# Attention-times-value product split over both PSUM partition halves, with the two partial sums joined on ScalarE and VectorE

A Trainium2 kernel in raw Bass, reviewed for correctness before it was run.

## The reference

~~~python
import math
import jax, jax.numpy as jnp
from jax import lax
import numpy as np
D_MODEL = 1024
BATCH = 1
SEQ = 1024
DEPTH = 2
N_META = 16
BLK = 128
PAD_LEAD = BLK - N_META
D_MIX = 2 * D_MODEL
N_MIXERS = 4
D_GROUP = D_MIX // N_MIXERS
HEAD_DIM = 64
N_HG = D_GROUP // HEAD_DIM
FOX_HEADS = N_HG
MLA_HEADS = N_HG
MLA_NOPE = HEAD_DIM
MLA_ROPE = 32
MLA_V = HEAD_DIM
MLA_Q_RANK = D_MODEL // 4
MLA_KV_RANK = D_MODEL // 8
DSA_HEADS = N_HG
DSA_KV = 2
IDX_HEADS = 8
IDX_DIM = 64
TOPK_MAX = 256
SWA_HEADS = N_HG
SWA_KV = 2
WINDOW = 128
REL_BUCKETS = 32
REL_MAX_DIST = 128
ROPE_BASE = 10000.0
LN_EPS = 1e-5
RMS_EPS = 1e-6
NEG = -1e30
ALPHA = (2 * DEPTH) ** 0.25
BETA = (8 * DEPTH) ** -0.25
IN_COLS = (
    ('a_q', FOX_HEADS * HEAD_DIM), ('a_k', FOX_HEADS * HEAD_DIM), ('a_v', FOX_HEADS * HEAD_DIM),
    ('a_f', FOX_HEADS), ('a_g', D_GROUP),
    ('b_cq', MLA_Q_RANK), ('b_ckv', MLA_KV_RANK), ('b_kr', MLA_ROPE), ('b_g', D_GROUP),
    ('c_q', DSA_HEADS * HEAD_DIM), ('c_k', DSA_KV * HEAD_DIM), ('c_v', DSA_KV * HEAD_DIM),
    ('c_iq', IDX_HEADS * IDX_DIM), ('c_ik', IDX_DIM), ('c_iw', IDX_HEADS), ('c_g', D_GROUP),
    ('d_q', SWA_HEADS * HEAD_DIM), ('d_k', SWA_KV * HEAD_DIM), ('d_v', SWA_KV * HEAD_DIM), ('d_g', D_GROUP),
)
VALUE_COLS = ('a_v', 'c_v', 'd_v')
D_IN = sum(s for _, s in IN_COLS)
kernel_name = 'hymba_fox_mla_dsa_swa_deepnorm'
def split_cols(h):
    out = {}
    off = 0
    for name, size in IN_COLS:
        out[name] = h[..., off:off + size]
        off += size
    return out
def layer_norm(x, g, b):
    xf = x.astype(jnp.float32)
    mu = jnp.mean(xf, axis=-1, keepdims=True)
    var = jnp.mean(jnp.square(xf - mu), axis=-1, keepdims=True)
    y = (xf - mu) * lax.rsqrt(var + LN_EPS) * g.astype(jnp.float32) + b.astype(jnp.float32)
    return y.astype(x.dtype)
def rms_norm(x, g):
    xf = x.astype(jnp.float32)
    y = xf * lax.rsqrt(jnp.mean(jnp.square(xf), axis=-1, keepdims=True) + RMS_EPS) * g.astype(jnp.float32)
    return y.astype(x.dtype)
def rope(x, pos):
    half = x.shape[-1] // 2
    freqs = ROPE_BASE ** (-jnp.arange(half, dtype=jnp.float32) / half)
    ang = pos.astype(jnp.float32)[:, None] * freqs[None, :]
    cos = jnp.cos(ang)[:, None, :]
    sin = jnp.sin(ang)[:, None, :]
    x1 = x[..., :half].astype(jnp.float32)
    x2 = x[..., half:].astype(jnp.float32)
    return jnp.concatenate([x1 * cos - x2 * sin, x1 * sin + x2 * cos], axis=-1).astype(x.dtype)
def t5_bucket(dist):
    n = jnp.maximum(dist, 0)
    max_exact = REL_BUCKETS // 2
    nf = jnp.maximum(n, 1).astype(jnp.float32)
    large = max_exact + (jnp.log(nf / max_exact) / math.log(REL_MAX_DIST / max_exact)
                         * (REL_BUCKETS - max_exact)).astype(jnp.int32)
    large = jnp.minimum(large, REL_BUCKETS - 1)
    return jnp.where(n < max_exact, n, large)
def causal_dense_attention(q, k, v, key_valid, scale, decay=None):
    B, P, H, _ = q.shape
    dv = v.shape[-1]
    nb = P // BLK
    kpos = jnp.arange(P)
    def one_block(i):
        start = i * BLK
        qb = lax.dynamic_slice_in_dim(q, start, BLK, axis=1)
        tpos = start + jnp.arange(BLK)
        logits = jnp.einsum('bqhd,bkhd->bhqk', qb, k, preferred_element_type=jnp.float32) * scale
        if decay is not None:
            cq = lax.dynamic_slice_in_dim(decay, start, BLK, axis=2)
            logits = logits + cq[..., None] - decay[:, :, None, :]
        mask = (kpos[None, :] <= tpos[:, None]) & key_valid[None, :]
        probs = jax.nn.softmax(jnp.where(mask, logits, NEG), axis=-1)
        return jnp.einsum('bhqk,bkhd->bqhd', probs.astype(v.dtype), v)
    out = lax.map(one_block, jnp.arange(nb))
    return jnp.transpose(out, (1, 0, 2, 3, 4)).reshape(B, P, H * dv)
def mla_attention(c_q, c_kv, k_rope, g_q, g_kv, w_uq, w_ukv, pos, key_valid):
    B, P, _ = c_q.shape
    q = (rms_norm(c_q, g_q) @ w_uq).reshape(B, P, MLA_HEADS, MLA_NOPE + MLA_ROPE)
    q = jnp.concatenate([q[..., :MLA_NOPE], rope(q[..., MLA_NOPE:], pos)], axis=-1)
    kv = (rms_norm(c_kv, g_kv) @ w_ukv).reshape(B, P, MLA_HEADS, MLA_NOPE + MLA_V)
    k_pe = jnp.broadcast_to(rope(k_rope[:, :, None, :], pos), (B, P, MLA_HEADS, MLA_ROPE))
    k = jnp.concatenate([kv[..., :MLA_NOPE], k_pe], axis=-1)
    v = kv[..., MLA_NOPE:]
    return causal_dense_attention(q, k, v, key_valid, (MLA_NOPE + MLA_ROPE) ** -0.5)
def dsa_sparse_attention(q, k, v, iq, ik, iw, key_valid, rel_bias_c, top_k):
    B, P, G, R, d = q.shape
    nb = P // BLK
    kpos = jnp.arange(P)
    gather = jax.vmap(lambda arr, idx: arr[idx])
    def one_block(i):
        start = i * BLK
        tpos = start + jnp.arange(BLK)
        qb = lax.dynamic_slice_in_dim(q, start, BLK, axis=1)
        iqb = lax.dynamic_slice_in_dim(iq, start, BLK, axis=1)
        iwb = lax.dynamic_slice_in_dim(iw, start, BLK, axis=1)
        s = jnp.einsum('bqhd,bkd->bqhk', iqb, ik, preferred_element_type=jnp.float32) * IDX_DIM ** -0.5
        score = jnp.einsum('bqhk,bqh->bqk', jax.nn.relu(s), iwb.astype(jnp.float32)) * IDX_HEADS ** -0.5
        adm = (kpos[None, :] <= tpos[:, None]) & key_valid[None, :]
        score = jnp.where(adm[None], score, NEG)
        _, idx = lax.top_k(score, top_k)
        k_sel = gather(k, idx)
        v_sel = gather(v, idx)
        logits = jnp.einsum('bqgrd,bqkgd->bgrqk', qb, k_sel, preferred_element_type=jnp.float32) * d ** -0.5
        bias = rel_bias_c[t5_bucket(tpos[None, :, None] - idx)].astype(jnp.float32)
        bias = bias.reshape(B, BLK, top_k, G, R).transpose(0, 3, 4, 1, 2)
        sel_ok = (idx <= tpos[None, :, None]) & key_valid[idx]
        logits = jnp.where(sel_ok[:, None, None], logits + bias, NEG)
        probs = jax.nn.softmax(logits, axis=-1)
        return jnp.einsum('bgrqk,bqkgd->bqgrd', probs.astype(v.dtype), v_sel)
    out = lax.map(one_block, jnp.arange(nb))
    return jnp.transpose(out, (1, 0, 2, 3, 4, 5)).reshape(B, P, G * R * d)
def sliding_window_sink_attention(q, k, v, key_valid, rel_bias_d, sinks):
    B, P, G, R, d = q.shape
    nb = P // BLK
    qb = q.reshape(B, nb, BLK, G, R, d)
    kb = k.reshape(B, nb, BLK, G, d)
    vb = v.reshape(B, nb, BLK, G, d)
    zero = jnp.zeros_like(kb[:, :1])
    kk = jnp.concatenate([jnp.concatenate([zero, kb[:, :-1]], axis=1), kb], axis=2)
    vv = jnp.concatenate([jnp.concatenate([zero, vb[:, :-1]], axis=1), vb], axis=2)
    qi = jnp.arange(BLK)
    kj = jnp.arange(2 * BLK)
    dist = BLK + qi[:, None] - kj[None, :]
    kabs = (jnp.arange(nb)[:, None] - 1) * BLK + kj[None, :]
    kval = (kabs >= 0) & key_valid[jnp.clip(kabs, 0, P - 1)]
    mask = ((dist >= 0) & (dist < WINDOW))[None] & kval[:, None, :]
    bias = rel_bias_d[t5_bucket(dist)].astype(jnp.float32)
    bias = bias.reshape(BLK, 2 * BLK, G, R).transpose(2, 3, 0, 1)
    logits = jnp.einsum('bnqgrd,bnkgd->bngrqk', qb, kk, preferred_element_type=jnp.float32) * d ** -0.5 + bias
    logits = jnp.where(mask[None, :, None, None], logits, NEG)
    sink = sinks.astype(jnp.float32).reshape(G, R)[None, None, :, :, None, None]
    m = jnp.maximum(jnp.max(logits, axis=-1, keepdims=True), sink)
    e = jnp.exp(logits - m)
    probs = e / (jnp.sum(e, axis=-1, keepdims=True) + jnp.exp(sink - m))
    out = jnp.einsum('bngrqk,bnkgd->bnqgrd', probs.astype(v.dtype), vv)
    return out.reshape(B, P, G * R * d)
def hybrid_layer(x, pos, key_valid, rel_bias, top_k, w_in, b_f, g_q, g_kv, w_uq, w_ukv, sinks, w_out, ln_g, ln_b):
    B, P, _ = x.shape
    h = split_cols(x @ w_in)
    qa = h['a_q'].reshape(B, P, FOX_HEADS, HEAD_DIM)
    ka = h['a_k'].reshape(B, P, FOX_HEADS, HEAD_DIM)
    va = h['a_v'].reshape(B, P, FOX_HEADS, HEAD_DIM)
    logf = jax.nn.log_sigmoid(h['a_f'].astype(jnp.float32) + b_f.astype(jnp.float32))
    decay = jnp.transpose(jnp.cumsum(logf, axis=1), (0, 2, 1))
    out_a = causal_dense_attention(qa, ka, va, key_valid, HEAD_DIM ** -0.5, decay)
    out_b = mla_attention(h['b_cq'], h['b_ckv'], h['b_kr'], g_q, g_kv, w_uq, w_ukv, pos, key_valid)
    rc = DSA_HEADS // DSA_KV
    out_c = dsa_sparse_attention(
        h['c_q'].reshape(B, P, DSA_KV, rc, HEAD_DIM),
        h['c_k'].reshape(B, P, DSA_KV, HEAD_DIM),
        h['c_v'].reshape(B, P, DSA_KV, HEAD_DIM),
        h['c_iq'].reshape(B, P, IDX_HEADS, IDX_DIM), h['c_ik'], h['c_iw'],
        key_valid, rel_bias[:, :DSA_HEADS], top_k)
    rd = SWA_HEADS // SWA_KV
    out_d = sliding_window_sink_attention(
        h['d_q'].reshape(B, P, SWA_KV, rd, HEAD_DIM),
        h['d_k'].reshape(B, P, SWA_KV, HEAD_DIM),
        h['d_v'].reshape(B, P, SWA_KV, HEAD_DIM),
        key_valid, rel_bias[:, DSA_HEADS:], sinks)
    mixed = jnp.concatenate([
        out_a * jax.nn.silu(h['a_g']), out_b * jax.nn.silu(h['b_g']),
        out_c * jax.nn.silu(h['c_g']), out_d * jax.nn.silu(h['d_g'])], axis=-1)
    y = mixed @ w_out
    return layer_norm(ALPHA * x + y, ln_g, ln_b)
def setup_inputs(seed: int = 0) -> dict:
    key = jax.random.key(seed)
    ks = jax.random.split(key, 16)
    f32 = jnp.float32
    col_scale = jnp.asarray(np.concatenate(
        [np.full((s,), BETA if name in VALUE_COLS else 1.0, dtype=np.float32) for name, s in IN_COLS]))
    ukv_scale = jnp.concatenate([jnp.ones((MLA_HEADS, MLA_NOPE), f32),
                                 jnp.full((MLA_HEADS, MLA_V), BETA, f32)], axis=-1).reshape(-1)
    return {
        'x': jax.random.normal(ks[0], (BATCH, SEQ, D_MODEL), f32),
        'meta_tokens': jax.random.normal(ks[1], (N_META, D_MODEL), f32),
        'ln0_g': 1.0 + 0.02 * jax.random.normal(ks[2], (D_MODEL,), f32),
        'ln0_b': 0.02 * jax.random.normal(ks[3], (D_MODEL,), f32),
        'rel_bias': 0.5 * jax.random.normal(ks[4], (REL_BUCKETS, DSA_HEADS + SWA_HEADS), f32),
        'w_in': jax.random.normal(ks[5], (DEPTH, D_MODEL, D_IN), f32) * D_MODEL ** -0.5 * col_scale,
        'b_f': 1.0 + 0.1 * jax.random.normal(ks[6], (DEPTH, FOX_HEADS), f32),
        'mla_gq': 1.0 + 0.02 * jax.random.normal(ks[7], (DEPTH, MLA_Q_RANK), f32),
        'mla_gkv': 1.0 + 0.02 * jax.random.normal(ks[8], (DEPTH, MLA_KV_RANK), f32),
        'w_uq': jax.random.normal(ks[9], (DEPTH, MLA_Q_RANK, MLA_HEADS * (MLA_NOPE + MLA_ROPE)), f32) * MLA_Q_RANK ** -0.5,
        'w_ukv': jax.random.normal(ks[10], (DEPTH, MLA_KV_RANK, MLA_HEADS * (MLA_NOPE + MLA_V)), f32) * MLA_KV_RANK ** -0.5 * ukv_scale,
        'sinks': 0.5 * jax.random.normal(ks[11], (DEPTH, SWA_HEADS), f32),
        'w_out': jax.random.normal(ks[12], (DEPTH, D_MIX, D_MODEL), f32) * D_MIX ** -0.5 * BETA,
        'ln_g': 1.0 + 0.02 * jax.random.normal(ks[13], (DEPTH, D_MODEL), f32),
        'ln_b': 0.02 * jax.random.normal(ks[14], (DEPTH, D_MODEL), f32),
    }
def reference(x, meta_tokens, ln0_g, ln0_b, rel_bias, w_in, b_f, mla_gq, mla_gkv, w_uq, w_ukv, sinks, w_out, ln_g, ln_b):
    B, S, D = x.shape
    lead = jnp.concatenate([jnp.zeros((B, PAD_LEAD, D), x.dtype),
                            jnp.broadcast_to(meta_tokens[None].astype(x.dtype), (B, N_META, D))], axis=1)
    h = jnp.concatenate([lead, x], axis=1)
    P = h.shape[1]
    pos = jnp.arange(P) - PAD_LEAD
    key_valid = pos >= 0
    top_k = min(TOPK_MAX, S // 4)
    h = layer_norm(h, ln0_g, ln0_b)
    for l in range(DEPTH):
        h = hybrid_layer(h, pos, key_valid, rel_bias, top_k, w_in[l], b_f[l], mla_gq[l], mla_gkv[l],
                         w_uq[l], w_ukv[l], sinks[l], w_out[l], ln_g[l], ln_b[l])
    return h[:, BLK:]
_drawn_inputs = setup_inputs
def setup_inputs(seed=0):
    import zlib
    import numpy as np
    out = dict(_drawn_inputs(seed))
    spreads = {}
    factors = {'meta_tokens': 8.0,
     'ln0_g': 2.778,
     'ln0_b': 2.973,
     'rel_bias': 8.0,
     'b_f': 8.0,
     'mla_gq': 8.0,
     'mla_gkv': 8.0,
     'w_uq': 6.925,
     'w_ukv': 4.798,
     'sinks': 8.0}
    for name, (base, spread) in spreads.items():
        noise = np.random.default_rng([zlib.crc32(name.encode()), seed]).standard_normal(out[name].shape)
        drawn = base * np.exp(spread * noise) if base else spread * noise
        out[name] = __import__('jax').numpy.asarray(drawn.astype(out[name].dtype))
    for name, factor in factors.items():
        out[name] = (out[name] * factor).astype(out[name].dtype)
    return out
~~~

## The kernel before

This version passed the check below.

Parts that the change does not touch are left out, as marked.

~~~python
from contextlib import ExitStack
import concourse.bass as bass
from concourse import mybir
F32 = mybir.dt.float32
F32R = mybir.dt.float32r
BF16 = mybir.dt.bfloat16
ALU = mybir.AluOpType
ACT = mybir.ActivationFunctionType
AX = mybir.AxisListType
D_MODEL, SEQ, DEPTH = 1024, 1024, 2
N_META, BLK = 16, 128
PAD = BLK - N_META
NB = SEQ // BLK + 1
NPAD = NB * BLK
NTOK = NPAD - PAD
KT = D_MODEL // BLK
HD, NH = 64, 8
ROPE = 32
Q_RANK, KV_RANK = 256, 128
TOPK = 256
ALPHA = (2 * DEPTH) ** 0.25
LN_EPS, RMS_EPS = 1e-5, 1e-6
NEG = -1e30
TAKEN = -3e38
A_SCALE = HD ** -0.5
B_SCALE = (HD + ROPE) ** -0.5
IW_SCALE = NH ** -0.5
CHUNKS = [(0, 348), (348, 348), (696, 344)]
LAG = 2
ORDER = [8, 7, 0, 4, 3, 2, 1, 6, 5]
BANK = {8: 0, 7: 0, 0: 2, 4: 2, 3: 0, 2: 1, 1: 0, 6: 2, 5: 0}
MT_PER_LAYER = 40
LINE = 384
TOP_OPS = (NB - 2) * (TOPK // 4)
# ... lines 35 to 59 left out
class Plan:
# ... lines 61 to 218 left out
    def head(self, l, br, h):
# ... lines 220 to 250 left out
        for i in ORDER:
# ... lines 252 to 262 left out
            s = dict(l=l, br=br, h=h, i=i, step=step, k0=k0, n=n, nb=nb, w=w, bank=bank, waits=waits,
                     slots=slots, tg=tg, ntg=ntg, row=row, rwaits=rwaits, a=a, og=og, hu=hu,
                     ds=self.take("ds") if br == "D" else None)
            self.normalise()
# ... lines 267 to 287 left out
def build(nc, t_in, out):
    plan = Plan()
    items = plan.items
    resid = [nc.dram_tensor(f"resid{l}", (NTOK, D_MODEL), F32, kind="Internal").ap() for l in range(DEPTH)]
    mixed = [nc.dram_tensor(f"mixed{l}", (16, BLK, NTOK), F32, kind="Internal").ap() for l in range(DEPTH)]
    lines = nc.dram_tensor("lines", (2 * NH, LINE), F32, kind="Internal")
    band = nc.dram_tensor("band", (NH, BLK, 256), F32, kind="Internal").ap()
    ctx = ExitStack()
    with ctx:
        def sb(name, shape, dt=F32):
            return ctx.enter_context(nc.sbuf_tensor(name, shape, dt))
        def sem(name):
            return ctx.enter_context(nc.semaphore(name))
# ... lines 301 to 310 left out
        with nc.sbuf_tensor("qk", [BLK, 4 * NTOK], F32) as qk:
# ... lines 312 to 332 left out
        with nc.sbuf_tensor("cT", [BLK, 3, NPAD], F32) as cT:
# ... lines 334 to 341 left out
        with nc.sbuf_tensor("near", [BLK, 2, 256], F32) as near:
# ... lines 343 to 363 left out
        nmax = small[:, 40:44]
        psums = small[:, 44:48]
        rinv = small[:, 48:52]
        esink = small[:, 52:56]
        stats = small[:, 56:80].rearrange("p (r c) -> p r c", r=2)
        mv = small[:, 80:84].rearrange("p (r c) -> p r c", r=2)
        rstd = small[:, 84:88].rearrange("p (r c) -> p r c", r=2)
        top8 = small[:, 88:96]
        cstat = small[:, 96:100].rearrange("p (r c) -> p r c", r=2)
        crs = small[:, 100:104].rearrange("p (r c) -> p r c", r=2)
        iws = small[:, 104:176].rearrange("p (b h) -> p b h", b=NB)
        bf = sb("bf", [BLK, DEPTH * 72])
        fz = sb("fz", [BLK, NB, 16])
        fw = cT[:, 0, 0:6 * 72].rearrange("p (a b) -> p a b", a=6)
        f3 = [fw[:, j, :].rearrange("p (b h) -> p b h", b=NB) for j in range(6)]
        squares = sb("squares", [BLK, Q_RANK], BF16)
        ps_s = ctx.enter_context(nc.psum_tensor("ps_s", [BLK, 4, 512], F32))
        ps_t = ctx.enter_context(nc.psum_tensor("ps_t", [BLK, 2, 512], F32))
        ps_o = ctx.enter_context(nc.psum_tensor("ps_o", [BLK, 2, 512], F32))
        rtmp = sb("rtmp", [BLK, 348])
        anti_in = rtmp[:, 0:BLK]
        names = """pj_full pj_act pj_dve s_full relu_full relu_done acc_done max_done exp_done es_done
                   rec_done nrm_done t_full pv_done o_free y_full y_free cum_in cum_full cum_free
                   ms_done mask_done ln_var ln_rs ln_done dve_chain pool_chain act_chain half_done gate_in
                   cn_raw cn_rs cn_done consts line_full line_ready line_stored band_stored lnp_ld fe_in fe_out top_step
                   zero_done small_done hi_done bias_done up_ld decay_hi decay_done""".split()
        S = {n: sem(n) for n in names}
        t_act, t_dve = sem("t_act"), sem("t_dve")
        w_ld = [sem(f"w_ld{i}") for i in range(2)]
        h_ld = sem("h_ld")
        near_ld = [sem(f"near_ld{i}") for i in range(2)]
        mx_st = [sem(f"mx_st{i}") for i in range(2)]
        mb_ld = [sem(f"mb_ld{i}") for i in range(2)]
        r_ld = [sem(f"r_ld{i}") for i in range(2)]
        x_st = [sem(f"x_st{i}") for i in range(2)]
        vw_ld = sem("vw_ld")
        wo_ld = [sem(f"wo_ld{i}") for i in range(4)]
        block = ctx.enter_context(nc.Block())
        def vw_need(l, what):
            return 16 * (6 * l + {"TC": 1, "TA": 2, "TB": 3, "VB": 6}[what])
        w_used, vw_used, head_end, head_of = {}, {}, {}, {}
        for it in items:
            if it["kind"] == "mt":
                w_used[it["wt"]] = it["groups"][-1][0] + 1
            if it["kind"] == "tm":
                vw_used[(it["l"], it["what"])] = it["groups"][-1][0] + 1
            if it["kind"] == "qb":
                vw_used[(it["l"], "U")] = it["groups"][-1][0] + 1
            if it["kind"] == "qk":
                if it["hu"] is not None:
                    head_end[(it["br"], it["hu"])] = it["step"] + 1
                    head_of[(it["br"], it["hu"])] = it["h"]
        ct_end = {it["cn"]: it["tg"] + 1 for it in items if it["kind"] == "ct"}
        c_end = {it["l"]: it["step"] + 1 for it in items if it["kind"] == "qk" and it["br"] == "C"}
        gate_ready, at = {}, 0
        for it in items:
            if it["kind"] == "mt" and it["what"] == "G":
                at = it["groups"][-1][3]
            if it["kind"] == "pv":
                gate_ready[it["og"]] = at
        gcount, hcount = [0], [0]
        f_tmp = cT[:, 0, 1024:1152]
        by_act = []
        for it in items:
            if it["kind"] in ("xt", "ct", "tp"):
                for tg in range(it["tg"], it["tg"] + {"xt": 2, "ct": 1}.get(it["kind"], it.get("ntg"))):
                    by_act.append((tg, tg % 2 == 0 or it.get("br") in ("A", "D")))
        by_act = [v for _, v in sorted(by_act)]
        def all_left(eng, n):
            if n:
                act_n = sum(by_act[:n])
                if act_n:
                    eng.wait_ge(t_act, act_n)
                if n - act_n:
                    eng.wait_ge(t_dve, n - act_n)
        def bank_left(eng, tg):
            if tg >= 2:
                n = sum(by_act[:tg - 1])
                if by_act[tg - 2]:
                    eng.wait_ge(t_act, n)
                else:
                    eng.wait_ge(t_dve, tg - 1 - n)
        def ln_rows(b):
            return N_META if b == 0 else BLK
        def tok0(b):
# ... lines 449 to 459 left out
        def _(sp):
            for dst, src in ((ident, "ident"), (anti_in, "anti"), (upper1, "upper1"), (rel, "rel_bias"),
                             (rope_t, "rope_t"), (bf, "b_f")):
                sp.dma_start(dst[:], t_in[src]).then_inc(S["consts"], 16)
            sp.dma_start(onehot, t_in["onehot"]).then_inc(S["consts"], 16)
            sp.dma_start(lmask, t_in["lmask"]).then_inc(S["consts"], 16)
            sp.dma_start(small[:, 0:24], t_in["small"]).then_inc(S["consts"], 16)
            sp.dma_start(head_row, t_in["head_row"]).then_inc(S["consts"], 16)
            def load_ln(l):
                sp.dma_start(ln_g, t_in["ln_g"][lnset(l)]).then_inc(S["lnp_ld"], 16)
                sp.dma_start(ln_b, t_in["ln_b"][lnset(l)]).then_inc(S["lnp_ld"], 16)
            def load_w_out(l, j):
                sp.dma_start(w_out[:, 4 * j:4 * j + 4, :], t_in["w_out"][l, :, 4 * j:4 * j + 4, :]
                             ).then_inc(wo_ld[j], 16)
            def store_lines():
                sp.wait_ge(S["line_ready"], 1)
                for j in range(2):
                    sp.dma_start(lines.ap()[NH * j:NH * (j + 1), :], line_sb[:, LINE * j:LINE * (j + 1)]
                                 ).then_inc(S["line_stored"], 16)
                sp.wait_ge(S["line_stored"], 32)
                sp.dma_start(band, bass.AP(lines, NH * LINE + BLK - 1, [[LINE, NH], [-1, BLK], [1, 256]])
                             ).then_inc(S["band_stored"], 16)
            def load_w(wt):
                if wt >= DEPTH * MT_PER_LAYER:
# ... lines 484 to 488 left out
            def load_hankel(hu):
# ... lines 490 to 493 left out
                src = bass.AP(lines, head_of[("C", hu)] * LINE, [[1, BLK], [1, 256]])
                sp.dma_start(hankel[:], src).then_inc(h_ld, 16)
            def load_near(hu):
                if hu >= DEPTH * NH:
# ... lines 498 to 502 left out
                if hu == 0:
                    sp.wait_ge(S["band_stored"], 16)
                sp.dma_start(near[:, hu % 2, :], band[head_of[("D", hu)]]).then_inc(near_ld[hu % 2], 16)
            load_ln(-1)
            x_dram = t_in["x"]
            for it in items:
                kind, l = it["kind"], it["l"]
                if kind == "ln":
                    ln, b = it["ln"], it["b"]
                    M = ln_rows(b)
                    if l < 0:
                        if ln >= 2:
                            sp.wait_ge(S["ln_done"], ln - 1)
                        src = t_in["meta_tokens"] if b == 0 else x_dram[0, BLK * (b - 1):BLK * b, :]
                        sp.dma_start(res_in[0:M, ln % 2, :], src).then_inc(r_ld[ln % 2], 16)
                    done = [(ln - 1, b - 1)] if b > (1 if l == DEPTH - 1 else 0) else []
                    if b == NB - 1:
                        done.append((ln, b))
                    for n, c in done:
                        sp.wait_ge(S["ln_done"], n + 1)
                        M = ln_rows(c)
# ... lines 524 to 542 left out
                if kind == "ms" and it["what"] == "A":
# ... lines 544 to 546 left out
                    if l == 0:
                        sp.wait_ge(S["line_stored"], 32)
                        load_hankel(0)
                    load_near(NH * l)
# ... lines 551 to 557 left out
                if kind == "pv":
# ... lines 559 to 561 left out
                    tile = "ABCD".index(it["br"]) * 4 + it["h"] // 2
                    sp.wait_ge(S["o_free"], og + 1)
                    sp.dma_start(mixed[l][tile, r0:r0 + HD, c0:c0 + w], mixg[r0:r0 + HD, og % 2, 0:w]
                                 ).then_inc(mx_st[og % 2], 16)
# ... lines 566 to 580 left out
                if kind == "y":
                    yy, b, ln = it["yy"], it["b"], it["upto"]["ln"]
                    M = ln_rows(b)
# ... lines 584 to 595 left out
        def _(pe):
            pe.wait_ge(S["consts"], 16 * 10)
            pe.wait_ge(S["small_done"], 1)
            pe.matmul(ps_o[0:NH, 0, 0:LINE], rel[:, 0:NH], onehot[:, 0:LINE], start=True, stop=True)
            pe.matmul(ps_o[0:NH, 1, 0:LINE], rel[:, NH:2 * NH], onehot[:, LINE:2 * LINE],
                      start=True, stop=True).then_inc(S["line_full"], 1)
            for it in items:
                kind, l = it["kind"], it["l"]
                if kind == "xt":
                    M = ln_rows(it["b"])
# ... lines 606 to 632 left out
                elif kind == "ct":
                    tg = it["tg"]
                    pe.wait_ge(S["cn_done"], it["cn"] + 1)
                    bank_left(pe, tg)
                    for j in range(3):
# ... lines 638 to 710 left out
                                    extra.append((dst[:, w - wd:w], anti[:, r0:r0 + M],
                                                  bias[:, it["hu"] % 2, j, 256 - wd:256]))
                        for j, (q, k) in enumerate(terms):
                            mm = pe.matmul(dst, q, k[:, it["k0"] + c * w:it["k0"] + (c + 1) * w],
                                           start=(j == 0), stop=(j == len(terms) - 1))
                        for j, (d2, lhs, rhs) in enumerate(extra):
                            mm = pe.matmul(d2, lhs, rhs, start=False, stop=True, skip_group_check=True)
                    mm.then_inc(S["s_full"], 1)
                elif kind == "tp":
                    M = ln_rows(it["i"])
                    pe.wait_ge(S["nrm_done"], it["step"] + 1)
                    for j in range(it["ntg"]):
                        tg = it["tg"] + j
                        bank_left(pe, tg)
                        for c, (kb, _) in enumerate(it["slots"][4 * j:4 * j + 4]):
                            mm = pe.transpose(ps_t[:, tg % 2, c * BLK:c * BLK + M],
                                              probs[0:M, it["row"], kb * BLK:(kb + 1) * BLK], ident[0:M, 0:M])
                        mm.then_inc(S["t_full"], 1)
                elif kind == "pv":
                    br, h, a, og = it["br"], it["h"], it["a"], it["og"]
                    all_left(pe, it["tg"] + it["ntg"])
                    if og >= 2:
                        pe.wait_ge(S["o_free"], og - 1)
                    w = N_META if a == 0 else 256
                    r0 = HD * (h % 2)
                    src = pair_slots(br, a)
                    for j, (kb, slot) in enumerate(src):
                        if br in "AB":
                            v = v_tok[:, kb, h * HD:(h + 1) * HD]
                        else:
                            c0 = (0 if br == "C" else 128) + HD * (h // (NH // 2))
                            v = vc_tok[:, kb, c0:c0 + HD]
                        mm = pe.matmul(ps_o[r0:r0 + HD, og % 2, 0:w], v, probs_t[:, og % 2, slot, 0:w],
                                       start=(j == 0), stop=(j == len(src) - 1))
                    mm.then_inc(S["pv_done"], 1)
                elif kind == "y":
                    yy, bank = it["yy"], it["bank"]
                    M = ln_rows(it["b"])
                    pe.wait_ge(mb_ld[yy % 2], 16 * (yy // 2 + 1))
                    waits(pe, it["waits"])
                    for k in range(16):
                        if it["first"] and k % 4 == 0:
                            pe.wait_ge(wo_ld[k // 4], 16 * (l + 1))
                        for half in range(2):
                            mm = pe.matmul(ps_s[0:M, bank + half, :], mix_in[:, yy % 2, k, 0:M],
                                           w_out[:, k, half * 512:(half + 1) * 512],
                                           start=(k == 0), stop=(k == 15))
                    mm.then_inc(S["y_full"], 1)
        @block.scalar
        def _(act):
            chain = [0]
            def link(ins):
                chain[0] += 1
                ins.then_inc(S["act_chain"], 1)
                act.wait_ge(S["act_chain"], chain[0])
            act.wait_ge(S["consts"], 16 * 10)
            order = list(items)
            for j in range(len(order) - 1):
                if order[j]["kind"] == "qk" and order[j + 1]["kind"] == "tp":
                    order[j], order[j + 1] = order[j + 1], order[j]
            for it in order:
                kind, l = it["kind"], it["l"]
                if kind == "xt":
                    b = it["b"]
                    M = ln_rows(b)
                    for tg in (it["tg"], it["tg"] + 1):
                        if by_act[tg]:
                            act.wait_ge(S["t_full"], tg + 1)
                            src = ps_t[:, tg % 2, :].rearrange("p (c t) -> p c t", c=4)[:, :, 0:M]
                            k = 4 * (tg - it["tg"])
                            nc.scalar.activation(xT[:, k:k + 4, col0(b):col0(b) + M], src, ACT.Copy).then_inc(t_act, 1)
                elif kind == "tm":
                    b, what = it["b"], it["what"]
                    g, bank, _, nth = it["groups"][0]
                    act.wait_ge(S["pj_full"], g + 1)
                    if what == "TB" and b == 0 and it["upto"]["pv"]:
                        act.wait_ge(S["o_free"], it["upto"]["pv"])
                    if what == "TC":
                        nc.scalar.activation(vc_tok[:, b, :], ps_s[:, bank, 0:256], ACT.Copy)
                        nc.scalar.activation(fz[:, b, :], ps_s[:, bank, 256:272], ACT.Copy).then_inc(S["pj_act"], 1)
                    elif what in ("TA", "VB"):
                        nc.scalar.activation(v_tok[:, b, :], ps_s[:, bank, :], ACT.Copy).then_inc(S["pj_act"], 1)
                    else:
                        c = it["cn"]
                        if c >= 2:
                            act.wait_ge(S["t_full"], ct_end[c - 2])
                        if b == 0:
                            act.wait_ge(S["line_stored"], 32)
                        nc.scalar.activation(cn[:, c % 2, :], ps_s[:, bank, 0:384], ACT.Copy)
                        link(nc.scalar.activation(squares[:, 0:Q_RANK], ps_s[:, bank, 0:Q_RANK], ACT.Square,
                                                  accum_out=cstat[:, c % 2, 0:1]))
                        nc.scalar.activation(squares[:, 0:KV_RANK], ps_s[:, bank, Q_RANK:384], ACT.Square,
                                             accum_out=cstat[:, c % 2, 1:2]).then_inc(S["pj_act"], 1)
                        act.wait_ge(S["pj_act"], nth)
                elif kind == "ct":
                    tg, b = it["tg"], it["b"]
                    if not by_act[tg]:
                        continue
                    act.wait_ge(S["t_full"], tg + 1)
                    for j in range(3):
                        gain = gq[:, 2 * l + j:2 * l + j + 1] if j < 2 else gkv[:, l:l + 1]
# ... lines 812 to 814 left out
                elif kind == "cum":
                    act.wait_ge(S["fe_in"], it["cum"] + 1)
                    nc.scalar.activation(fw[:, 2, :], fw[:, 1, :], ACT.Exp, scale=-1.0).then_inc(S["fe_out"], 1)
                    act.wait_ge(S["cum_full"], it["cum"] + 1)
                    act.wait_ge(S["line_stored"], 32)
                    act.wait_ge(S["zero_done"], 2 + l)
                    nc.scalar.activation(decay[0:NH, :].rearrange("p (c t) -> p c t", c=3), ps_s[0:NH, 0:3, 0:3 * BLK],
                                         ACT.Copy, scale=-1.0).then_inc(S["decay_hi"], 1)
                elif kind == "mt":
                    what = it["what"]
                    for (g, bank, _, nth), (c0, w) in zip(it["groups"], it["chunks"]):
                        act.wait_ge(S["pj_full"], g + 1)
                        ps = ps_s[:, bank, 0:w]
                        cs = slice(c0, c0 + w)
# ... lines 829 to 846 left out
                        elif what == "G":
                            if it["upto"]["pv"]:
                                act.wait_ge(S["o_free"], it["upto"]["pv"])
                            a = nc.scalar.activation(gate[:, cs], ps, ACT.Tanh, scale=0.5)
                            done = S["gate_in"]
# ... lines 852 to 854 left out
                elif kind == "kb":
                    for (g, bank, _, nth), (c0, w) in zip(it["groups"], it["chunks"]):
                        act.wait_ge(S["pj_full"], g + 1)
                        nc.scalar.activation(k_t[0][0:HD, c0:c0 + w], ps_s[0:HD, bank, 0:w], ACT.Copy)
                        nc.scalar.activation(k_t[1][0:HD, c0:c0 + w], ps_s[HD:BLK, bank, 0:w],
                                             ACT.Copy).then_inc(S["pj_act"], 1)
                elif kind == "qb":
                    for (g, bank, _, nth), (c0, w) in zip(it["groups"], it["chunks"]):
                        act.wait_ge(S["pj_full"], g + 1)
                        nc.scalar.activation(q_t[it["h"] % 2][0:HD, c0:c0 + w], ps_s[0:HD, bank, 0:w], ACT.Copy,
                                             scale=B_SCALE).then_inc(S["half_done"], 1)
                elif kind == "ix":
                    act.wait_ge(S["relu_full"], it["ix"] + 1)
                    waits(act, it["rwaits"])
                    dst = probs[:, it["row"], PAD:PAD + it["n"]].rearrange("p (c t) -> p c t", c=it["nb"])
                    nc.scalar.activation(dst, ps_s[:, it["bank"]:it["bank"] + it["nb"], 0:it["w"]],
                                         ACT.Relu).then_inc(S["relu_done"], 1)
                elif kind == "qk":
                    br, i, step = it["br"], it["i"], it["step"]
                    M = ln_rows(i)
                    act.wait_ge(S["max_done"], step + 1)
                    if br == "D":
                        s0 = NH * l + it["h"]
                        nc.scalar.activation(esink[0:M, step % 4:step % 4 + 1], sink[0:M, s0:s0 + 1], ACT.Exp,
                                             bias=nmax[0:M, step % 4:step % 4 + 1]).then_inc(S["es_done"], 1)
                    off = p_off(br, i)
                    p = probs[0:M, it["row"], off:off + it["n"]]
                    nc.scalar.activation(p, p, ACT.Exp, scale=-1.0, bias=nmax[0:M, step % 4:step % 4 + 1],
                                         accum_out=psums[0:M, step % 4:step % 4 + 1]).then_inc(S["exp_done"], 1)
                elif kind == "tp":
                    i, og = it["i"], it["og"]
                    M = ln_rows(i)
                    c0 = BLK if (i and i % 2 == 0) else 0
                    if og >= 2:
                        act.wait_ge(S["pv_done"], og - 1)
                    act.wait_ge(S["ms_done"], it["upto"]["ms"])
                    for j in range(it["ntg"]):
                        tg = it["tg"] + j
                        if not by_act[tg]:
                            continue
                        act.wait_ge(S["t_full"], tg + 1)
                        for c, slot, k in runs([s for _, s in it["slots"][4 * j:4 * j + 4]]):
                            src = ps_t[:, tg % 2, c * BLK:(c + k) * BLK].rearrange("p (k t) -> p k t", k=k)[:, :, 0:M]
                            a = nc.scalar.activation(probs_t[:, og % 2, slot:slot + k, c0:c0 + M], src, ACT.Copy)
                        a.then_inc(t_act, 1)
        @block.vector
        def _(dve):
            chain = [0]
            def link(ins):
                chain[0] += 1
                ins.then_inc(S["dve_chain"], 1)
                dve.wait_ge(S["dve_chain"], chain[0])
            dve.wait_ge(S["consts"], 16 * 10)
            dve.tensor_copy(anti[:], anti_in)
            link(dve.tensor_tensor(f_tmp, upper1[:, 0:BLK], ident[:], ALU.subtract))
            dve.memset(causal[:, 0:NTOK - BLK], 0.0)
            dve.tensor_scalar(tri_b, f_tmp, NEG, None, ALU.mult)
            dve.tensor_scalar(nsink, sink, -1.0, None, ALU.mult).then_inc(S["small_done"], 1)
            dve.wait_ge(S["line_full"], 1)
            dve.tensor_tensor(line_sb, ps_o[0:NH, :, 0:LINE], lmask, ALU.add).then_inc(S["line_ready"], 1)
            top = {"next": TOP_OPS}
            def top_ops(l, count):
                for _ in range(count):
                    if top["next"] >= TOP_OPS:
                        return
                    i, r = NB - 1 - top["next"] // (TOPK // 4), top["next"] % (TOPK // 4)
                    top["next"] += 1
                    n = keys_of(i)
                    sc = score[:, s_off[i]:s_off[i] + n]
                    if r:
                        dve.wait_ge(S["top_step"], top["steps"])
                    if r % 2 == 0:
                        dve.max(top8, sc).then_inc(S["top_step"], 1)
                    else:
                        dve.match_replace(sc, top8, sc, TAKEN).then_inc(S["top_step"], 1)
                    top["steps"] = top.get("steps", 0) + 1
                    if r == TOPK // 4 - 1:
                        dve.wait_ge(S["top_step"], top["steps"])
                        m = sel[:, s_off[i]:s_off[i] + n]
                        if l > 0 and i == NB - 1:
# ... lines 935 to 938 left out
            for it in items:
                kind, l = it["kind"], it["l"]
                if kind == "ln":
                    ln, b = it["ln"], it["b"]
                    M, r = ln_rows(b), ln % 2
                    if b == 0 or (l == DEPTH - 1 and b == 1):
                        dve.wait_ge(S["lnp_ld"], 32 * (l + 2))
                        if l >= 0:
                            dve.wait_ge(S["pj_full"], vw_used[(l, "U")])
# ... lines 948 to 970 left out
                elif kind == "cum":
# ... lines 972 to 975 left out
                    link(dve.tensor_scalar(fw[:, 1, :], fw[:, 0, :], -1.0, None, ALU.mult))
                    dve.tensor_tensor(fw[:, 1, :], fw[:, 0, :], fw[:, 1, :], ALU.max).then_inc(S["fe_in"], 1)
                    dve.wait_ge(S["fe_out"], it["cum"] + 1)
                    e, s_, s2, acc = fw[:, 2, :], fw[:, 3, :], fw[:, 4, :], fw[:, 1, :]
                    link(dve.tensor_scalar(s_, e, 2.0, None, ALU.add))
# ... lines 981 to 995 left out
                elif kind == "ix":
# ... lines 997 to 1001 left out
                    if it["first"]:
                        if i == 2:
                            for j in range(2):
                                dve.wait_ge(x_st[j], 16 * len([m for m in range(it["upto"]["ln"]) if m % 2 == j]))
                            dve.wait_ge(S["t_full"], it["upto"]["tg"])
                        dve.tensor_scalar(sc, src, w, None, ALU.mult).then_inc(S["acc_done"], 1)
                    else:
                        dve.wait_ge(S["acc_done"], ix - 6)
                        dve.scalar_tensor_tensor(sc, src, w, sc, ALU.mult, ALU.add).then_inc(S["acc_done"], 1)
                    if it["last"]:
                        dve.wait_ge(S["acc_done"], ix + 1)
# ... lines 1013 to 1015 left out
                elif kind == "mt":
                    what = it["what"]
                    if what == "G":
                        for (g, bank, _, nth), (c0, w) in zip(it["groups"], it["chunks"]):
                            gcount[0] += 1
                            dve.wait_ge(S["gate_in"], gcount[0])
                            dve.scalar_tensor_tensor(gate[:, c0:c0 + w], gate[:, c0:c0 + w], 1.0,
                                                     ps_s[:, bank, 0:w], ALU.add, ALU.mult).then_inc(S["pj_dve"], 1)
# ... lines 1024 to 1052 left out
                elif kind == "qb":
                    for (g, bank, _, nth), (c0, w) in zip(it["groups"], it["chunks"]):
                        hcount[0] += 1
                        dve.wait_ge(S["half_done"], hcount[0])
                        q = q_t[it["h"] % 2][64:96, c0:c0 + w]
                        dve.scalar_tensor_tensor(rtmp[64:96, 0:w], ps_s[96:128, bank, 0:w], B_SCALE,
# ... lines 1059 to 1063 left out
                elif kind == "xt":
                    b = it["b"]
                    M = ln_rows(b)
                    for tg in (it["tg"], it["tg"] + 1):
                        if not by_act[tg]:
                            dve.wait_ge(S["t_full"], tg + 1)
                            src = ps_t[:, tg % 2, :].rearrange("p (c t) -> p c t", c=4)[:, :, 0:M]
                            k = 4 * (tg - it["tg"])
                            dve.tensor_copy(xT[:, k:k + 4, col0(b):col0(b) + M], src).then_inc(t_dve, 1)
                elif kind == "tp":
                    i, og = it["i"], it["og"]
                    M = ln_rows(i)
                    c0 = BLK if (i and i % 2 == 0) else 0
                    groups = [j for j in range(it["ntg"]) if not by_act[it["tg"] + j]]
                    if groups:
                        if og >= 2:
                            dve.wait_ge(S["pv_done"], og - 1)
                        dve.wait_ge(S["ms_done"], it["upto"]["ms"])
                    for j in groups:
# ... lines 1083 to 1088 left out
                elif kind == "ct":
                    c = it["cn"]
                    tg, b = it["tg"], it["b"]
                    dve.wait_ge(S["cn_rs"], c + 1)
                    dve.tensor_scalar(cn[:, c % 2, 0:Q_RANK], cn[:, c % 2, 0:Q_RANK], crs[:, c % 2, 0:1], None, ALU.mult)
                    dve.tensor_scalar(cn[:, c % 2, Q_RANK:384], cn[:, c % 2, Q_RANK:384], crs[:, c % 2, 1:2], None,
                                      ALU.mult).then_inc(S["cn_done"], 1)
                    if not by_act[tg]:
                        dve.wait_ge(S["t_full"], tg + 1)
# ... lines 1098 to 1102 left out
                elif kind == "qk":
                    br, step = it["br"], it["step"]
                    M = ln_rows(it["i"])
# ... lines 1106 to 1121 left out
                    dve.tensor_tensor_reduce(split(probs[0:M, it["row"], off:off + n]),
                                             ps_s[0:M, it["bank"]:it["bank"] + it["nb"], 0:it["w"]], split(shape),
                                             -1.0, nsink[0:M, s0:s0 + 1] if br == "D" else -TAKEN, ALU.add, ALU.min,
                                             nm).then_inc(S["max_done"], 1)
                    if br != "C":
                        top_ops(l, 2 if it["i"] <= 2 else 1)
                elif kind == "rec":
                    step = it["step"]
                    M = ln_rows(it["i"])
                    c = slice(step % 4, step % 4 + 1)
                    dve.wait_ge(S["exp_done"], step + 1)
                    if it["br"] == "D":
                        dve.wait_ge(S["es_done"], it["ds"] + 1)
                        link(dve.tensor_tensor(psums[0:M, c], psums[0:M, c], esink[0:M, c], ALU.add))
                    dve.reciprocal(rinv[0:M, c], psums[0:M, c]).then_inc(S["rec_done"], 1)
                    top_ops(l, 1)
                elif kind == "pv":
                    og, a = it["og"], it["a"]
                    r0 = HD * (it["h"] % 2)
                    c0, w = (0, N_META) if a == 0 else (N_META + 256 * (a - 1), 256)
                    dve.wait_ge(S["pv_done"], og + 1)
                    if og >= 2:
                        dve.wait_ge(mx_st[og % 2], 16 * (og // 2))
                    dve.wait_ge(S["pj_dve"], gate_ready[og])
                    dve.scalar_tensor_tensor(mixg[r0:r0 + HD, og % 2, 0:w], ps_o[r0:r0 + HD, og % 2, 0:w], 0.5,
                                             gate[r0:r0 + HD, c0:c0 + w], ALU.mult, ALU.mult).then_inc(S["o_free"], 1)
        @block.gpsimd
        def _(pool):
            chain = [0]
            def link(ins):
                chain[0] += 1
                ins.then_inc(S["pool_chain"], 1)
                pool.wait_ge(S["pool_chain"], chain[0])
            def split_bias(hu):
                if hu >= DEPTH * NH:
                    return
                pool.wait_ge(h_ld, 16 * (hu + 1))
                if hu % NH < 2:
                    last = NH * (hu // NH + 1) - 1
                    pool.wait_ge(S["max_done"], head_end[("D", last)])
                else:
                    pool.wait_ge(S["s_full"], head_end[("C", hu - 2)])
                link(nc.gpsimd.tensor_copy(bias[:, hu % 2, 0, :], hankel[:]))
                nc.gpsimd.tensor_tensor(bias[:, hu % 2, 1, :], hankel[:], bias[:, hu % 2, 0, :].bitcast(F32),
                                        ALU.subtract).then_inc(S["bias_done"], 1)
                pool.wait_ge(S["bias_done"], hu + 1)
            nc.gpsimd.memset(xT[:, :, 0:PAD], 0.0).then_inc(S["zero_done"], 1)
            pool.wait_ge(S["consts"], 16 * 10)
            pool.wait_ge(S["zero_done"], 1)
            for it in items:
# ... lines 1172 to 1179 left out
                elif kind == "tm" and it["what"] == "TB":
                    r = it["cn"] % 2
                    pool.wait_ge(S["pj_act"], it["groups"][0][3])
                    if it["cn"] >= 2:
                        pool.wait_ge(S["cn_done"], it["cn"] - 1)
                    link(nc.gpsimd.tensor_scalar(crs[:, r, 0:1], cstat[:, r, 0:1], 1.0 / Q_RANK, RMS_EPS,
                                                 ALU.mult, ALU.add))
                    link(nc.gpsimd.tensor_scalar(crs[:, r, 1:2], cstat[:, r, 1:2], 1.0 / KV_RANK, RMS_EPS,
                                                 ALU.mult, ALU.add))
                    link(nc.gpsimd.tensor_tensor(crs[:, r, 0:1], crs[:, r, 0:1], halfneg, ALU.pow))
                    nc.gpsimd.tensor_tensor(crs[:, r, 1:2], crs[:, r, 1:2], halfneg, ALU.pow).then_inc(S["cn_rs"], 1)
                    pool.wait_ge(S["cn_rs"], it["cn"] + 1)
                elif kind == "cum":
                    pool.wait_ge(S["line_stored"], 32)
                    pool.wait_ge(S["line_ready"], 1)
                    if l > 0:
                        pool.wait_ge(S["pj_full"], vw_used[(l - 1, "U")])
# ... lines 1197 to 1220 left out
                elif kind == "rec":
                    step = it["step"]
                    M = ln_rows(it["i"])
# ... lines 1224 to 1262 left out
def kernel(**inputs):
# ... lines 1264 to 1267 left out
    L = DEPTH
# ... lines 1269 to 1296 left out
    arrays["head_row"] = np.tile(np.eye(32, NH, dtype=f32), (BLK // 32, 1)) * (np.arange(BLK) < 64)[:, None].astype(f32)
# ... lines 1298 to 1316 left out
    t_in = {k[3:]: nc.dram_tensor(k, v.shape, mybir.dt.from_np(v.dtype), kind="ExternalInput").ap()
            for k, v in arrays.items()}
    out = nc.dram_tensor("out", (1, SEQ, D_MODEL), F32, kind="ExternalOutput").ap()
# ... lines 1320 to 1323 left out
~~~

## The change

The product of probabilities and values used only 64 of the 128 output columns of the PE array per head. The change sends alternate key blocks to the two 64-partition halves of the same `ps_o` bank, so neighbouring matmuls land in different column tiles and can overlap. ScalarE copies the half that belongs to the other parity into `mixg`. VectorE adds the head's own half to it, and the gate multiply then runs as before.

~~~diff
--- before.py
+++ after.py
@@ -384,9 +384,9 @@
         anti_in = rtmp[:, 0:BLK]
         names = """pj_full pj_act pj_dve s_full relu_full relu_done acc_done max_done exp_done es_done
                    rec_done nrm_done t_full pv_done o_free y_full y_free cum_in cum_full cum_free
                    ms_done mask_done ln_var ln_rs ln_done dve_chain pool_chain act_chain half_done gate_in
-                   cn_raw cn_rs cn_done consts line_full line_ready line_stored band_stored lnp_ld fe_in fe_out top_step
+                   other_in sum_done cn_raw cn_rs cn_done consts line_full line_ready line_stored band_stored lnp_ld fe_in fe_out top_step
                    zero_done small_done hi_done bias_done up_ld decay_hi decay_done""".split()
         S = {n: sem(n) for n in names}
         t_act, t_dve = sem("t_act"), sem("t_dve")
         w_ld = [sem(f"w_ld{i}") for i in range(2)]
@@ -420,9 +420,9 @@
             if it["kind"] == "mt" and it["what"] == "G":
                 at = it["groups"][-1][3]
             if it["kind"] == "pv":
                 gate_ready[it["og"]] = at
-        gcount, hcount = [0], [0]
+        gcount, hcount, sums = [0], [0], [0]
         f_tmp = cT[:, 0, 1024:1152]
         by_act = []
         for it in items:
             if it["kind"] in ("xt", "ct", "tp"):
@@ -731,18 +731,18 @@
                     all_left(pe, it["tg"] + it["ntg"])
                     if og >= 2:
                         pe.wait_ge(S["o_free"], og - 1)
                     w = N_META if a == 0 else 256
-                    r0 = HD * (h % 2)
                     src = pair_slots(br, a)
                     for j, (kb, slot) in enumerate(src):
+                        r0 = HD * ((h + j) % 2)
                         if br in "AB":
                             v = v_tok[:, kb, h * HD:(h + 1) * HD]
                         else:
                             c0 = (0 if br == "C" else 128) + HD * (h // (NH // 2))
                             v = vc_tok[:, kb, c0:c0 + HD]
                         mm = pe.matmul(ps_o[r0:r0 + HD, og % 2, 0:w], v, probs_t[:, og % 2, slot, 0:w],
-                                       start=(j == 0), stop=(j == len(src) - 1))
+                                       start=(j < 2), stop=(j >= len(src) - 2))
                     mm.then_inc(S["pv_done"], 1)
                 elif kind == "y":
                     yy, bank = it["yy"], it["bank"]
                     M = ln_rows(it["b"])
@@ -896,8 +896,15 @@
                         for c, slot, k in runs([s for _, s in it["slots"][4 * j:4 * j + 4]]):
                             src = ps_t[:, tg % 2, c * BLK:(c + k) * BLK].rearrange("p (k t) -> p k t", k=k)[:, :, 0:M]
                             a = nc.scalar.activation(probs_t[:, og % 2, slot:slot + k, c0:c0 + M], src, ACT.Copy)
                         a.then_inc(t_act, 1)
+                elif kind == "pv" and it["a"]:
+                    og, r0 = it["og"], HD * (it["h"] % 2)
+                    act.wait_ge(S["pv_done"], og + 1)
+                    if og >= 2:
+                        act.wait_ge(mx_st[og % 2], 16 * (og // 2))
+                    nc.scalar.activation(mixg[r0:r0 + HD, og % 2, :], ps_o[HD - r0:BLK - r0, og % 2, 0:256],
+                                         ACT.Copy).then_inc(S["other_in"], 1)
         @block.vector
         def _(dve):
             chain = [0]
             def link(ins):
@@ -1142,10 +1149,18 @@
                     dve.wait_ge(S["pv_done"], og + 1)
                     if og >= 2:
                         dve.wait_ge(mx_st[og % 2], 16 * (og // 2))
                     dve.wait_ge(S["pj_dve"], gate_ready[og])
-                    dve.scalar_tensor_tensor(mixg[r0:r0 + HD, og % 2, 0:w], ps_o[r0:r0 + HD, og % 2, 0:w], 0.5,
-                                             gate[r0:r0 + HD, c0:c0 + w], ALU.mult, ALU.mult).then_inc(S["o_free"], 1)
+                    m = mixg[r0:r0 + HD, og % 2, 0:w]
+                    o = ps_o[r0:r0 + HD, og % 2, 0:w]
+                    if a:
+                        sums[0] += 1
+                        dve.wait_ge(S["other_in"], sums[0])
+                        dve.tensor_tensor(m, o, m, ALU.add).then_inc(S["sum_done"], 1)
+                        dve.wait_ge(S["sum_done"], sums[0])
+                        o = m
+                    dve.scalar_tensor_tensor(m, o, 0.5, gate[r0:r0 + HD, c0:c0 + w],
+                                             ALU.mult, ALU.mult).then_inc(S["o_free"], 1)
         @block.gpsimd
         def _(pool):
             chain = [0]
             def link(ins):
~~~

## The check

The check is the build for the chip, then a run in the instruction-level simulator with its race detector on. The run must end, and the outputs must be finite and agree with the reference within bounds. The ways it can end:

A. it passes
B. a data race: two accesses to the same memory (SBUF, PSUM or DRAM) that nothing orders, a PSUM bank conflict among them
C. a semaphore race: a wait that different increments can meet, or an increment or clear that is not ordered with a wait and can change what the wait sees
D. deadlock or hang: instructions wait on each other for ever, whether the build finds the cycle, the simulator stops, or the run times out
E. NaN or inf turns up in an output or on the way
F. wrong values: finite, but they differ from the reference by more than the check allows
G. a read of memory that was never written or still holds another tile's data, or an access out of bounds
H. the build refuses the kernel: no space, an operand or instruction that the hardware rules do not allow, or a check of the builder such as low-precision accumulation
I. the chip stops the program with an error

## The review, before the run

**Accumulation bits in `ps_o`.** Two groups are now open at once in bank `og % 2`. They start with `start=(j < 2)` at `r0 = HD * ((h + j) % 2)`, so one covers partitions 0–63 and the other 64–127. Per the Trainium skill's PSUM page, a starting matmul clears written-bits over the bank times the 32-partition quadrants it writes. Quadrants 0–1 and 2–3 are disjoint, so j=1 does not clear the bits of j=0, and j=2 accumulates. A simulator or group check that tracked whole banks would break here. This place deserves the least trust.

**Source counts.** The order 8,7 | 0 | 4,3 | 2,1 | 6,5 gives pairs a=4,0,2,1,3. For a>0, causal branches should have 2a+1 key blocks (3 to 9) and D should have 3, so both halves get a start over all 256 columns. For a=0 there is one block: `start` and `stop` are both true, only the own half is written, and both new consumer steps are skipped (`and it["a"]`, `if a:`). No unwritten PSUM is read.

**Stop flags.** `j >= len(src) - 2` closes one group in each half. `pv_done` rides on the last matmul only, and the other half ends one matmul earlier. PE completes matmuls in order. The untouched `y` code already relies on this, with one increment covering two banks.

**`ps_o` reuse.** ACT reads after `act.wait_ge(S["pv_done"], og + 1)`. DVE waits for `other_in`, adds, waits for `sum_done`, then increments `o_free`. PE rewrites the bank only after `pe.wait_ge(S["o_free"], og - 1)`, which transitively covers ACT's read. ACT and DVE never read one bank together, because DVE waits for ACT first. PE meanwhile writes only the other bank.

**`mixg` reuse.** The first writer is now ACT. It repeats `mx_st[og % 2] >= 16 * (og // 2)`; for og=2 that is 16, exactly the store of og=0. The store of `og` itself waits for `o_free`, so no later increment can satisfy that wait early. If `mixg` shared memory with a buffer that only DVE order protected, ACT could now write too soon. The allocation is not shown, but nothing visible suggests it.

**Counts.** `other_in` and `sum_done` each rise once per pv with a>0: 2 layers × 32 heads × 4 = 256. `sums[0]` rises in the same list order in which ACT increments. Each semaphore has one incrementing engine. About 71 semaphores are in use, below the 256 on the core, of which some are reserved.

**Deadlock.** ACT now blocks at a pv item. PE's pv needs the transposes copied out by earlier `tp` items, plus `o_free` for og-2. ACT's reordering only moves a `qk` past adjacent `tp` items, never past a pv. For `qk, tp, pv`, ACT runs `tp, qk, pv`, and every awaited event lies at or before that list position. SP's store of og-2 is also earlier and was already a DVE dependency. No cycle was found.

**Shapes and operand rules.** The source `ps_o[HD - r0:BLK - r0, ...]` is 64:128 for r0=0 and 0:64 for r0=64. ACT already moves data across halves in `k_t[1][0:HD, ...]` from `ps_s[HD:BLK, ...]`. `mixg[..., :]` must be 256 wide, which fits the largest `w`. The add has one PSUM input and one SBUF input. The gate multiply has two SBUF inputs that both start at r0. `mixg` goes to the F32 `mixed` by a plain SP DMA, so it should be F32.

**In-place DVE chain.** The add writes `m` over its own second input with the same pattern. The following multiply reads `m` after `dve.wait_ge(S["sum_done"], sums[0])`, so that read-after-write is guarded.

**Numerics.** Only the fp32 summation order changes. The 0.5 and the gate multiply apply to the full sum. A near-tie in layer 2's top-k could flip, but no more readily than before.

Chances: A 78%, B 5%, C 2%, D 4%, E 1%, F 4%, G 1%, H 4%, I 1%.

Forecast: A

## The result

The version passed the check. It also gave the right result on a Trainium2 chip.

## Which parts matter

Each of these was run through the same check:

- the change without its part at lines 900 to 900 (from `@block.vector`) of the kernel before: deadlocked ("DeadlockException: Deadlock detected! / simulate(): machine quiescent with 55 timeline(s) still parked — deadlock: /   core 0 I-128: parked on SemWait { wait: SyncWait { sync_type: semaphore, id: 114, ant_name: Some("o_free"), wait_mode: sem_ge_imm, wait_value: Some(1), wait_reg: None }, receive_overhead_ns: 0 }")
- the change without its part at lines 1146 to 1147 (from `dve.scalar_tensor_tensor(mixg[r0:r0 + HD, og % 2, 0:w], ps_o[r0:r0 + H`) of the kernel before: failed with a data race ("RaceCondition: Single-core race (core 0) / WRITE(mixg) without proper synchronization with prior op WRITE(mixg) which is DVE instruction #223, but this WRITE is only synchronized with DVE instructions through #221. / Prior Instruction I-21678 : DVE TensorScalarPtr wait:S[pj_dve]>=20 out=[dt.float32@mixg_set:[[512, 64], [1, 256]]] in=[dt.float32@ps_o_set:[[1024, 64], [1, 256]], 0.5, dt.float32@gate_set+784:[[1040, 64], [1, 256]]] op0=AluOpType.mult reverse0=False op1=AluOpType.mult reverse1=False apply_transpose=False is_tensor_scalar_addr=False is_scalar")

## Why

The version holds because two things are right: the split accumulation in PSUM, and the new hand-off from ScalarE to VectorE.

**Two open groups in one bank.** `r0 = HD * ((h + j) % 2)` sends alternate key blocks to partitions 0–63 and 64–127 of bank `og % 2`. The Trainium skill's PSUM page says that a starting matmul clears written-bits over the bank, but only in the 32-partition quadrants it writes. The start at j=1 therefore leaves the bits of j=0 alone, and j=2 adds to j=0. `start=(j < 2)` gives each half that is written exactly one start. With the old `start=(j == 0)`, the second half would have begun without a clear and could have added to the bank's earlier contents (not run).

**The short pair.** For a=0 the output is 16 tokens wide and only the head's own half is needed. Both consumers skip the join there, through `it["a"]` on ScalarE and `if a:` on VectorE. This needs `pair_slots` to give a single block for a=0. Its body is left out above, but the pass agrees with that.

**Who supplies `other_in`.** ScalarE increments it once per pv with a>0, and `sums[0]` counts the same items on VectorE.

The run without the ScalarE branch shows the dependency. In VectorE's code, `dve.wait_ge(S["other_in"], sums[0])` stands before the multiply that carries `.then_inc(S["o_free"], 1)`. With the ScalarE increment gone, VectorE is held at the first pv with a>0, and no later `o_free` increment is reached.

The tool names an instruction parked on `o_free` with wait value 1. The value shows that not even the first increment came, so the first pv already has a>0. That fits `ORDER`, which begins with 8, 7. SP's store wait `og + 1` at og=0 and PE's wait `og - 1` at og=2 both have this value. The message does not say which wait I-128 is.

**Two writers of `mixg`.** ScalarE now writes the slot first, and VectorE rewrites it twice. The `other_in` wait orders the add after the copy. `dve.wait_ge(S["sum_done"], sums[0])` orders the multiply after the add.

The run with the old VectorE multiply kept and the ScalarE copy in place reports a race between two writes to `mixg`. The prior write is the VectorE multiply, whose gate offset 784 = 16 + 256 × 3 is a=4. The printed text does not name the other write. ScalarE's copy is the only other writer in the code shown, and it waits on nothing that follows the multiply of its own `og`. That variant also never adds the second half, so its values would be wrong as well, but the race came first.

**Reuse of both buffers.** ScalarE repeats VectorE's wait `mx_st[og % 2]` at `16 * (og // 2)`, so it cannot overwrite a slot whose store is in flight. PE's `pe.wait_ge(S["o_free"], og - 1)` was written for one reader. It now covers ScalarE's read too, because `o_free` follows `other_in`. Dropping ScalarE's `mx_st` wait, or moving `o_free` ahead of the `other_in` wait, would open a race (neither run).

**Operands.** The race report prints `mixg` as float32 with a row step of 512, which is two slots of 256. `mixg[r0:r0 + HD, og % 2, :]` therefore matches the 256 columns it copies.

The evidence does not settle whether the change is faster, or how close the values come to the bounds. No variant tested the start and stop flags or the `mx_st` wait alone.

## On a chip

A simulator pass alone does not prove that silicon keeps the two groups apart: the Trainium skill's PSUM page says that the chip raises no error when one group clears another's bits, and that only a comparison with a reference shows it. Here the version also gave the right result on a Trainium2 chip, which answers that for the tested inputs. Nothing shown says whether the two column tiles really overlap in time.

## The review in hindsight

The forecast was right. Two steps decided it: finding that the two starts cover "Quadrants 0–1 and 2–3", so neither clears the other, and following `o_free` back through `sum_done` and `other_in` to ScalarE's read, so that PE's old wait still protects the bank.

Both variant runs bear on the hand-off in the second step, though neither tests PE's reuse of `ps_o`. Without ScalarE's increment the chain stops before the first `o_free`. Without VectorE's new part, its wait on that increment included, two writes to `mixg` are unordered.

The review named the accumulation bits as the place deserving the least trust. No variant altered them, so only the pass and the chip run support that part. Two of its open points on `mixg`, that it "must be 256 wide" and "should be F32", are settled by the race report, which prints float32 and a row step of 512. Its count of about 71 semaphores agrees with the code shown; the 256 increments rest on lines of `Plan` that are left out, and nothing shown contradicts them. No real flaw was found.

## What to carry to other kernels

When a second engine starts to write a buffer that one engine owned, check that it repeats the owner's reuse wait and that the old owner waits for it; the run without VectorE's new part shows the race when the old owner does not wait. When that wait stands before an older completion signal, every user of that signal depends on the new increment, as the deadlock shows. When an accumulation is split within one PSUM bank, give each part its own first-matmul flag and keep the parts in different 32-partition quadrants.
